# A change to a kernel

A Trainium2 kernel in raw Bass. Each change is traced through the code before it is run; then its result is given, and at the end why.

## The inputs

From the reference program:

~~~python
D_MODEL = 1024
BATCH = 1
SEQ = 2048
DEPTH = 2
GRID_W = 64
CTX_LEN = 256
HEAD_DIM = 64
N_Q_HEADS = 12
N_KV_HEADS = 4
Q_PER_KV = N_Q_HEADS // N_KV_HEADS
ATTN_W = N_Q_HEADS * HEAD_DIM
KV_W = N_KV_HEADS * HEAD_DIM
ROPE_THETA = 10000.0
ROPE_PAIRS = HEAD_DIM // 4
Q_BLOCK = 128
N_FGROUPS = 4
FGROUP_W = 64
FNET_W = N_FGROUPS * FGROUP_W
EVEN_MIX_W = ATTN_W + FNET_W
EVEN_IN_W = 2 * ATTN_W + 2 * KV_W + 2 * FNET_W
EVEN_SPLITS = [ATTN_W, 2 * ATTN_W, 2 * ATTN_W + KV_W, 2 * ATTN_W + 2 * KV_W, 2 * ATTN_W + 2 * KV_W + FNET_W]
MLSTM_HEADS = 4
MLSTM_HEAD_DIM = 256
MLSTM_W = MLSTM_HEADS * MLSTM_HEAD_DIM
CHUNK = 128
N_GATES = 4 * MLSTM_HEADS
ODD_IN_W = 5 * MLSTM_W + N_GATES
ODD_SPLITS = [MLSTM_W, 2 * MLSTM_W, 3 * MLSTM_W, 4 * MLSTM_W, 5 * MLSTM_W]
N_EVEN = (DEPTH + 1) // 2
N_ODD = DEPTH // 2
ALPHA = (2.0 * DEPTH) ** 0.25
BETA = (8.0 * DEPTH) ** -0.25
EPS = 1e-6
kernel_name = 'hybrid_gqa_fnet_mlstm_prefix_dit'
_drawn_inputs = setup_inputs
def setup_inputs(seed: int = 0) -> dict:
    key = jax.random.key(seed)
    ks = jax.random.split(key, 17)
    nrm = lambda k, shape, std: jax.random.normal(k, shape, jnp.float32) * std
    lin = jnp.linspace(3.0, 6.0, MLSTM_HEADS, dtype=jnp.float32)
    zer = jnp.zeros((MLSTM_HEADS,), jnp.float32)
    gate_base = jnp.concatenate([zer, lin, zer, lin])
    return {
        'x': nrm(ks[0], (BATCH, SEQ, D_MODEL), 1.0),
        'c': nrm(ks[1], (BATCH, D_MODEL), 1.0),
        'ctx': nrm(ks[2], (BATCH, CTX_LEN, D_MODEL), 1.0),
        'c_ctx': nrm(ks[3], (D_MODEL,), 1.0),
        'ada_w': nrm(ks[4], (DEPTH, D_MODEL, 3 * D_MODEL), 0.5 * D_MODEL ** -0.5),
        'ada_b': nrm(ks[5], (DEPTH, 3 * D_MODEL), 0.02),
        'post_ln_gain': 1.0 + nrm(ks[6], (DEPTH, D_MODEL), 0.02),
        'post_ln_bias': nrm(ks[7], (DEPTH, D_MODEL), 0.02),
        'even_w_in': nrm(ks[8], (N_EVEN, D_MODEL, EVEN_IN_W), D_MODEL ** -0.5),
        'even_q_gain': 1.0 + nrm(ks[9], (N_EVEN, HEAD_DIM), 0.02),
        'even_k_gain': 1.0 + nrm(ks[10], (N_EVEN, HEAD_DIM), 0.02),
        'even_f_gain': 1.0 + nrm(ks[11], (N_EVEN, N_FGROUPS, FGROUP_W), 0.02),
        'even_w_fmix': nrm(ks[12], (N_EVEN, N_FGROUPS, FGROUP_W, FGROUP_W), FGROUP_W ** -0.5),
        'even_w_out': nrm(ks[13], (N_EVEN, EVEN_MIX_W, D_MODEL), BETA * EVEN_MIX_W ** -0.5),
        'odd_w_in': nrm(ks[14], (N_ODD, D_MODEL, ODD_IN_W), D_MODEL ** -0.5),
        'odd_gate_bias': gate_base + nrm(ks[15], (N_ODD, N_GATES), 0.1),
        'odd_w_out': nrm(ks[16], (N_ODD, MLSTM_W, D_MODEL), BETA * MLSTM_W ** -0.5),
    }
def setup_inputs(seed=0):
    import zlib
    import numpy as np
    out = dict(_drawn_inputs(seed))
    spreads = {}
    factors = {'even_q_gain': 8.0, 'even_k_gain': 8.0, 'even_f_gain': 21.807}
    for name, (base, spread) in spreads.items():
        noise = np.random.default_rng([zlib.crc32(name.encode()), seed]).standard_normal(out[name].shape)
        drawn = base * np.exp(spread * noise) if base else spread * noise
        out[name] = __import__('jax').numpy.asarray(drawn.astype(out[name].dtype))
    for name, factor in factors.items():
        out[name] = (out[name] * factor).astype(out[name].dtype)
    return out
~~~

## The kernel

This version passes the check below. Parts that the changes do not touch are left out, as marked.

~~~python
from contextlib import ExitStack
import numpy as np
import concourse.bass as bass
from concourse import mybir
F32 = mybir.dt.float32
F32R = mybir.dt.float32r
ALU = mybir.AluOpType
ACT = mybir.ActivationFunctionType
AX = mybir.AxisListType
P = 128
D = 1024
KD = D // P
SEQ, CTX = 2048, 256
T = SEQ + CTX
NT = T // P
CT = CTX // P
LT = SEQ // P
GRID_W = 64
HD = 64
NQ, NKV = 12, 4
QPK = NQ // NKV
QW, KVW, FW = NQ * HD, NKV * HD, 256
# ... lines 23 to 25 left out
CH = 512
EPS = 1e-6
ALPHA = 4.0 ** 0.25
MASKED = 1e30
C_QK, C_V, C_U, C_GATE = 0, QW + KVW, QW + 2 * KVW, QW + 2 * KVW + FW
C1_K, C1_V, C1_Q, C1_GATE = (i * D for i in range(4))
VW = HD
class Memory:
    def __init__(self, nc):
        self.nc, self.stack, self.all, self.sems = nc, ExitStack(), ExitStack(), []
    def sb(self, name, shape, dt=F32):
        return self.stack.enter_context(self.nc.sbuf_tensor(name, shape, dt))
    def ps(self, name, shape=(P, 512)):
        return self.stack.enter_context(self.nc.psum_tensor(name, list(shape), F32))
    def sem(self, name, count=None):
        new = [self.nc.alloc_semaphore(name if count is None else f"{name}{i}") for i in range(count or 1)]
        self.sems += new
        return new[0] if count is None else new
# ... lines 44 to 55 left out
    def __init__(self, eng, sem, base=0):
        self.eng, self.sem, self.base, self.n = eng, sem, base, 0
# ... lines 58 to 62 left out
class Modulation:
# ... lines 64 to 68 left out
        self.wbuf, self.bias = m.sb(tag + "w", [P, nbuf, KD // 2, CH]), m.sb(tag + "bias", [1, 2, CH])
        self.rows, self.grow = m.sb(tag + "rows", [P, CH]), m.sb(tag + "grow", [2, CH])
        self.acc = [m.ps(tag + f"acc{i}") for i in range(nacc)]
        self.pcol, self.prow = m.ps(tag + "pcol"), m.ps(tag + "prow")
        self.ld, self.b_ld, self.const = m.sem(tag + "ld", nbuf), m.sem(tag + "b_ld", 2), m.sem(tag + "const")
        self.mm, self.out, self.col_mm, self.row_mm = (m.sem(tag + x) for x in ("mm", "acc_out", "col_mm", "row_mm"))
        self.row_out, self.stored, self.done = m.sem(tag + "row_out"), m.sem(tag + "stored"), m.sem(tag + "done")
    def load(self, eng, i):
# ... lines 77 to 79 left out
        src = self.a["ada_w"][l, h * 512:(h + 1) * 512, c * CH:(c + 1) * CH]
# ... lines 81 to 86 left out
    def products(self, pe, i):
        l, c, h = self.pieces[i]
        n = i // 2
        acc = self.acc[n % self.nacc]
        pe.wait_ge(self.ld[i % self.nbuf], 16 * (i // self.nbuf) + 16)
        if h == 0:
            pe.wait_ge(self.b_ld[n % 2], 16 * (n // 2) + 16)
            if n >= self.nacc:
                pe.wait_ge(self.out, n - self.nacc + 1)
            self.nc.tensor.matmul(acc[0:32, :], self.sel[0:1, 2:34], self.bias[:, n % 2, :], start=True, stop=False)
        for g in range(4):
            x = self.nc.tensor.matmul(acc[32 * g:32 * g + 32, :], self.sil[:, 4 * h + g, :], self.wbuf[:, i % self.nbuf, g, :],
                                      start=(h == 0 and g > 0), stop=(h == 1))
        x.then_inc(self.mm, 1)
# ... lines 101 to 117 left out
    def store(self, act, n):
        l, c = self.chunks[n]
        if self.turns[n]:
            return
        r = n - sum(self.turns[:n])
        act.wait_ge(self.row_mm, r + 1)
        act.wait_ge(self.stored, 16 * r)
        self.nc.scalar.activation(self.grow[:], self.prow[0:2, :], ACT.Copy).then_inc(self.row_out, 1)
        act.wait_ge(self.row_out, r + 1)
        act.dma_start(self.s["gates"][l, :, (c - 4) * CH:(c - 3) * CH], self.grow[:]).then_inc(self.stored, 16)
# ... lines 128 to 180 left out
def projections(nc, m, a, s, keep, layer):
# ... lines 182 to 191 left out
    K, RING, NST, NACC, PIECES, NX = len(steps), 2, 3, 3, 2, 3
    by_act = [c == 0 or (L0 and c >= GATED) for c, _ in steps]
    KP = KD // PIECES
# ... lines 195 to 202 left out
    half, eps, warm = m.sb(tag + "half", [P, 1]), m.sb(tag + "eps", [P, 1]), m.sb(tag + "warm", [P, 1])
    tp = [m.ps(tag + f"tp{i}", (P, 2, 512)) for i in range(2)]
# ... lines 205 to 216 left out
    ready, tr_done, hf_dve, hf_act = m.sem(tag + "ready"), m.sem(tag + "tr"), m.sem(tag + "hf_dve"), m.sem(tag + "hf_act")
    w_ld, w_hi, w_lo = m.sem(tag + "w_ld"), m.sem(tag + "w_hi"), m.sem(tag + "w_lo")
    hi_done, lo_done, mm_done = m.sem(tag + "hi"), m.sem(tag + "lo"), m.sem(tag + "mm")
    out_done, out_act, stored, warm_done = m.sem(tag + "out"), m.sem(tag + "out_act"), m.sem(tag + "stored", NST), m.sem(tag + "warm_d")
# ... lines 221 to 235 left out
    with nc.Block() as block:
# ... lines 237 to 261 left out
        def _(act):
            def load_w(j):
                c, i = divmod(j, PIECES)
                src = w_src[i * KP * P:(i + 1) * KP * P, c * CH:(c + 1) * CH].rearrange("(k p) n -> p k n", p=P)
# ... lines 266 to 271 left out
            def split_w(j):
                c, i = divmod(j, PIECES)
                part = slice(i * KP, (i + 1) * KP)
# ... lines 275 to 310 left out
            if not L0:
                act.wait_ge(g_ld, 48)
                nc.scalar.activation(by_tile(wg_hi), wg_st, ACT.Copy).then_inc(g_hi, 1)
            modulate(1)
            for k, (c, t) in enumerate(steps):
# ... lines 316 to 320 left out
                if by_act[k]:
                    act.wait_ge(mm_done, k + 1)
                    if k >= NST:
                        act.wait_ge(stored[k % NST], 16 * (k // NST))
                    nc.scalar.activation(stage[:, k % NST, :], acc[k % NACC][:], ACT.Silu if c else ACT.Copy).then_inc(out_act, 1)
                    if not L0:
# ... lines 327 to 329 left out
                        nc.scalar.activation(gst[:, t % 2, :], gacc[:, 0:P], ACT.Identity, bias=gbias[:]).then_inc(g_out, 1)
# ... lines 331 to 341 left out
        def _(pool):
            nc.gpsimd.memset(half[:], -0.5).then_inc(ready, 1)
            nc.gpsimd.memset(eps[:], EPS).then_inc(ready, 1)
            pool.wait_ge(ready, 2)
            def inverse_deviation(n):
                pool.wait_ge(var_done, n + 1)
                nc.gpsimd.tensor_tensor(rstd[:, n % 2, :], mv[:, n % 2, 1:2], eps[:], ALU.add).then_inc(ready, 1)
                pool.wait_ge(ready, n + 3)
                nc.gpsimd.tensor_tensor(rstd[:, n % 2, :], rstd[:, n % 2, :], half[:], ALU.pow).then_inc(rstd_done, 1)
            def low_w(j):
                c, i = divmod(j, PIECES)
                part = slice(i * KP, (i + 1) * KP)
                pool.wait_ge(w_ld, 16 * max(j, 1))
                pool.wait_ge(w_hi, max(j, 1))
                nc.gpsimd.tensor_tensor(wlo[:, c % 2, part, :], wst[:], whi[:, c % 2, part, :].bitcast(F32), ALU.subtract).then_inc(w_lo, 1)
# ... lines 357 to 359 left out
            if not L0:
                pool.wait_ge(g_ld, 48)
                pool.wait_ge(g_hi, 1)
                nc.gpsimd.tensor_tensor(by_tile(wg_lo), wg_st, by_tile(wg_hi).bitcast(F32), ALU.subtract).then_inc(g_lo, 1)
# ... lines 364 to 370 left out
        def _(dve):
# ... lines 372 to 383 left out
            def normalise(n):
                p = n % 2
                dve.wait_ge(rstd_done, n + 1)
                V.tensor_scalar(x[:, n % NX, :], x[:, n % NX, :], mv[:, p, 0:1], rstd[:, p, :], ALU.subtract, ALU.mult).then_inc(xn_done, 1)
            def modulate(n):
                staged_out(dve, n)
                dve.wait_ge(tr_done, n + 1)
                for k in range(KD // 2):
                    ins = V.tensor_scalar(hall[:, k, n, :], tp[n % 2][:, k // 4, (k % 4) * P:(k % 4 + 1) * P],
                                          mod[:, layer, 1, n, k:k + 1], mod[:, layer, 0, n, k:k + 1], ALU.mult, ALU.add)
                ins.then_inc(hf_dve, 1)
            def low(k):
                c, t = steps[k]
                dve.wait_ge(hi_done, k + 1)
                dve.wait_ge(hf_dve, t + 1)
                dve.wait_ge(hf_act, t + 1)
                V.tensor_tensor(h_lo[:, k % RING], hall[:, :, t, :], h_hi[:, k % RING].bitcast(F32), ALU.subtract).then_inc(lo_done, 1)
            def out_of_psum(k):
                c, t = steps[k]
                if by_act[k]:
                    return
                dve.wait_ge(mm_done, k + 1)
                if k >= NST:
                    dve.wait_ge(stored[k % NST], 16 * (k // NST))
                st = stage[:, k % NST, :]
                if c < GATED:
                    V.tensor_copy(st, acc[k % NACC][:]).then_inc(out_done, 1)
                else:
                    i = k - first_of[GATED]
                    dve.wait_ge(sg_done, i + 1)
                    V.tensor_tensor(st[:, NAR:], acc[k % NACC][:, NAR:], sg[:, NAR:], ALU.mult).then_inc(sgz_done, 1)
                    dve.wait_ge(sgz_done, i + 1)
                    V.tensor_tensor(st[:, 0:NAR], st[:, NAR:], sg[:, 0:NAR], ALU.mult).then_inc(out_done, 1)
# ... lines 417 to 425 left out
            V.tensor_tensor(wlo[:, 0, KP:KD, :], w1_st, whi[:, 0, KP:KD, :].bitcast(F32), ALU.subtract).then_inc(w1_lo, 1)
            modulate(1)
            normalise(2)
            for k, (c, t) in enumerate(steps):
# ... lines 430 to 437 left out
                out_of_psum(k)
        @block.tensor
        def _(pe):
            def turned(n):
                pe.wait_ge(xn_done, n + 1)
                if n >= 2:
                    pe.wait_ge(hf_dve, n - 1)
                    pe.wait_ge(hf_act, n - 1)
                for k in range(KD):
                    tr = nc.tensor.transpose(tp[n % 2][:, k // 4, (k % 4) * P:(k % 4 + 1) * P], x[:, n % NX, k * P:(k + 1) * P], keep["ident"][:])
                tr.then_inc(tr_done, 1)
            turned(0)
            turned(1)
            for k, (c, t) in enumerate(steps):
                if c == 0 and t + 2 < NT:
                    turned(t + 2)
                pe.wait_ge(lo_done, k + 1)
# ... lines 455 to 467 left out
                    for i in range(KD):
                        mm = split_mm(nc, gacc[:, 0:P], wg_hi[:, i, :], wg_lo[:, i, :], h_hi[:, r, i, :], h_lo[:, r, i, :], i == 0, i == KD - 1)
                    mm.then_inc(g_mm, 1)
    m.end()
def wait(eng, sem, base, n):
    if not (isinstance(n, int) and n <= 0):
        eng.wait_ge(sem, base + n)
def over_turns(eng, count, before, body, after=None):
    before()
    for p in range(2):
        body(p, p, 0)
    with eng.Fori(1, count // 2 - 1) as v:
        for p in range(2):
            body(2 * v + p, p, v)
    for p in range(2):
        body(count - 2 + p, p, count // 2 - 1)
    if after:
        after()
def tile(fn, count, n, p, v, step):
    q = (p + step) % 2
    w = v + (p + step - q) // 2
    if not isinstance(n, int) or 0 <= n + step < count:
# ... lines 490 to 533 stand in the diff
            mod.load(sp, 0)
# ... lines 535 to 709 stand in the diff
                    mod.products(pe, n)
                if n >= 2 and n % 2 == 0:
                    mod.fold(pe, n // 2 - 1)
def attention(nc, m, a, s, keep, kres, vres, tag, q0, nq, nb, nk):
    W = nq * P
    NP, NB = nk // 2, QPK * nb
    LAT = NP > 1
    TOTAL = NKV * NB
    RING, QB = 6, 2 if LAT else TOTAL
    U = 3 if LAT else 1
    C = NP // U
    spans = [(x, min(512, nk * P - x)) for x in range(0, nk * P, 512)]
    NS = len(spans)
    NX = nq * NS
    AHEAD = (2, 2, 2, 2, 2, 2, 2, 2, 0) if LAT else (0,)
    EXTRA = 2
    IN_DVE, IN_POOL = (0, 1, 3), (2, 5, 4, 6, 7, 8)
    qa, qb = m.sb(tag + "qa", [P, QB, W], F32R), m.sb(tag + "qb", [P, QB, W], F32R)
    qx = m.sb(tag + "qx", [P, QB, W], F32R) if LAT else qa
    e = m.sb(tag + "e", [P, RING, 2, W])
    mx = m.sb(tag + "mx", [P, NX])
# ... lines 731 to 736 left out
    st = [m.ps(tag + f"st{i}", (P, 2, 512)) for i in range(2)]
    slots = [m.ps(tag + f"sx{i}") for i in range(3)]
    acc = m.ps(tag + "acc")
# ... lines 740 to 743 left out
    x_ld, q_ld, row_ld = (m.sem(tag + x, QB) for x in ("x_ld", "q_ld", "row_ld"))
# ... lines 745 to 748 left out
    stored = m.sem(tag + "stored", 2)
    fixed = lambda n: isinstance(n, int)
    def over_blocks(eng, body):
# ... lines 752 to 755 left out
        V = NB // 2
        for g in range(NKV):
# ... lines 758 to 769 left out
    with nc.Block() as block:
        @block.sync
        def _(sp):
# ... lines 773 to 782 left out
            def row(n, p):
                sp.wait_ge(negm_done, n + 1)
                if fixed(n) and n == 0:
                    sp.wait_ge(zero_done, 1)
                for i in range(nq):
                    sp.dma_start(qb[HD:HD + 1, p, i * P:(i + 1) * P].bitcast(F32), negm[:, p, i:i + 1].bitcast(F32)).then_inc(row_ld[p], 16)
            def store(n, p):
                sp.wait_ge(o_done, n + 1)
                h = n // nb
                rows = bass.ds((q0 + (n % nb) * nq) * P, W)
                sp.dma_start(s["attn"][rows, bass.ds(h * HD, HD)].rearrange("(t p) d -> p t d", p=P), o[:, p % 2]).then_inc(stored[p % 2], 16)
# ... lines 794 to 797 left out
            row(0, 0)
            if not LAT:
                for n in range(1, TOTAL):
                    row(n, n)
            def body(g, n, p, v, nxt):
                more = LAT and not (fixed(n) and n + 2 >= TOTAL)
# ... lines 804 to 806 left out
                if LAT and nxt is not None:
                    row(n + 1, 1 - p)
                if not (fixed(n) and n == 0):
                    store(n - 1, prev_p(p, 1))
# ... lines 811 to 814 left out
            store(TOTAL - 1, TOTAL - 1)
            for i in range(2):
                sp.wait_ge(stored[i], 16 * (TOTAL // 2))
        @block.scalar
        def _(act):
            def weights(n, p, j):
                k = n * NP + j
                act.wait_ge(st_mm, k + 1)
                if not (fixed(k) and k < RING):
# ... lines 824 to 833 left out
            def out(n, p):
                act.wait_ge(pv_mm, (n + 1) * NP)
                if not (fixed(n) and n < 2):
                    act.wait_ge(fold_mm, n - 1)
                nc.scalar.activation(ot[:, p % 2, :], acc[:, 0:W], ACT.Copy).then_inc(ot_done, 1)
            def body(g, n, p, v, nxt):
                if not (fixed(n) and n == 0):
# ... lines 841 to 846 left out
        def _(pool):
            nc.gpsimd.memset(ones[:], 1.0).then_inc(ones_done, 1)
            def sums(n, p):
                pool.wait_ge(e_done, n * NP + 6)
                if not (fixed(n) and n == 0):
                    pool.wait_ge(asum_done, n)
                nc.gpsimd.tensor_tensor(acc_p[:], e[:, pair(p, 2)], e[:, pair(p, 5)], ALU.add).then_inc(add_p, 1)
                for i, j in enumerate(IN_POOL[2:]):
                    pool.wait_ge(e_done, n * NP + j + 1)
                    pool.wait_ge(add_p, n * 5 + i + 1)
                    nc.gpsimd.tensor_tensor(acc_p[:], acc_p[:], e[:, pair(p, j)], ALU.add).then_inc(add_p, 1)
                pool.wait_ge(add_d, n * 2 + 2)
                pool.wait_ge(add_p, n * 5 + 5)
                nc.gpsimd.tensor_tensor(acc_p[:], acc_p[:], acc_d[:], ALU.add).then_inc(comb_done, 1)
                pool.wait_ge(comb_done, n + 1)
                if not (fixed(n) and n < 2):
                    pool.wait_ge(fold_mm, n - 1)
                nc.gpsimd.tensor_tensor(asum[:, p % 2, :], acc_p[:, 0, :], acc_p[:, 1, :], ALU.add).then_inc(asum_done, 1)
            def body(g, n, p, v, nxt):
                if LAT:
                    sums(n, p)
# ... lines 868 to 870 left out
        def _(dve):
            V = nc.vector
            V.memset(qb[HD:P].bitcast(F32), 0.0).then_inc(zero_done, 1)
            def maxima(n, p, x):
                dve.wait_ge(sx_mm, n * NX + x + 1)
                if x == 0 and not (fixed(n) and n == 0):
                    dve.wait_ge(negm_done, n)
                V.tensor_reduce(mx[:, x:x + 1], slots[x % NSX][:, 0:spans[x % NS][1]], AX.X, ALU.max).then_inc(sx_max, 1)
            def bias(n, p, v):
                dve.wait_ge(sx_max, (n + 1) * NX)
                if not (fixed(n) and n < QB):
                    dve.wait_ge(row_ld[p], v * (16 * nq))
                V.tensor_reduce(negm[:, p, :], mx[:].rearrange("p (s c) -> p s c", s=nq), AX.X, ALU.max, negate=True).then_inc(negm_done, 1)
            def add(n, p, i):
# ... lines 885 to 933 left out
        def _(pe):
            mm = nc.tensor.matmul
            def high_scores(n, p, v, g, x):
# ... lines 937 to 942 left out
                lo, width = spans[x % NS]
                i = x // NS
                mm(slots[x % NSX][:, 0:width], qx[:, p, i * P:(i + 1) * P], kres[:, g, lo:lo + width], start=True, stop=True).then_inc(sx_mm, 1)
            def scores(g, n, p, v, j):
# ... lines 947 to 952 left out
                dst = st[(NP * p + j) % 2]
# ... lines 954 to 1021 left out
class OutWeights:
# ... lines 1023 to 1028 left out
        self.ld, self.hi, self.lo = (m.sem(self.tag + x) for x in ("ld", "hi", "lo"))
# ... lines 1030 to 1032 left out
    def high_part(self, act, k):
        act.wait_ge(self.ld, k * 16 + 16)
        self.nc.scalar.activation(self.whi[:, k, :], self.wst[:], ACT.Copy).then_inc(self.hi, 1)
    def low_part(self, pool, k):
        pool.wait_ge(self.hi, k + 1)
        self.nc.gpsimd.tensor_tensor(self.wlo[:, k, :], self.wst[:], self.whi[:, k, :].bitcast(F32), ALU.subtract).then_inc(self.lo, 1)
def fourier(nc, m, a, s, keep, out_weights):
# ... lines 1040 to 1049 left out
    pg, py, po = m.ps("fo_pg"), [m.ps(f"fo_py{i}") for i in range(2)], [m.ps(f"fo_po{i}") for i in range(2)]
    ld, chain, z_done = m.sem("fo_ld"), m.sem("fo_chain"), m.sem("fo_z_done")
    g_mm, g_done = m.sem("fo_g_mm"), m.sem("fo_g_done")
    y_mm, y_out, o_mm, o_out, stored = m.sem("fo_y_mm"), m.sem("fo_y_out"), m.sem("fo_o_mm"), m.sem("fo_o_out"), m.sem("fo_stored", 2)
    out_weights.signals(m)
    outs = [(j, R, r, (H + 1 + r if j == 0 else min(r, R - r)), j == 1 and r > H) for j, (_, R, _) in enumerate(jobs) for r in range(R)]
    with nc.Block() as block:
        @block.sync
        def _(sp):
# ... lines 1059 to 1065 left out
            for n, (j, R, r, _, _) in enumerate(outs):
                sp.wait_ge(o_out, n + 1)
                rows = s["four"][0:CTX] if j == 0 else s["four"][CTX:T]
# ... lines 1069 to 1117 left out
        def _(pe):
# ... lines 1119 to 1134 left out
            for n, (j, R, r, slot, conj) in enumerate(outs):
# ... lines 1136 to 1141 left out
                for h in range(2):
                    cols = slice(h * P, (h + 1) * P)
                    for c, terms in enumerate((((re, co), (im, si)), ((re, si), (nim, co)))):
                        if j == 0:
                            terms = terms[:1]
                        dst = py[n % 2][:, (2 * h + c) * P:(2 * h + c + 1) * P]
# ... lines 1148 to 1153 left out
def mixer_out(nc, m, a, s, keep, layer, out, out_weights):
# ... lines 1155 to 1169 left out
    eps, held = m.sb(tag + "eps", [P, 1]), m.sb(tag + "held", [P, 1])
    stats, mv, rstd, half = m.sb(tag + "stats", [P, 2, 6]), m.sb(tag + "mv", [P, 2]), m.sb(tag + "rstd", [P, 1]), m.sb(tag + "half", [P, 1])
    tp, acc = [m.ps(tag + f"tp{i}", (P, 2, 512)) for i in range(2)], [m.ps(tag + f"acc{i}", (P, 2, 512)) for i in range(2)]
    const = m.sem(tag + "const")
    in_ld, x_ld, y_done, x_used = m.sem(tag + "in_ld", 2), m.sem(tag + "x_ld", 2), m.sem(tag + "y_done", 2), m.sem(tag + "x_used", 2)
    tr_done, hi_done, lo_done = m.sem(tag + "tr"), m.sem(tag + "hi"), m.sem(tag + "lo")
    mm_done, chain, var_done, rstd_done = m.sem(tag + "mm"), m.sem(tag + "chain"), m.sem(tag + "var"), m.sem(tag + "rstd_d")
    nrm_done, fin_done, stored, ready, h_sum = m.sem(tag + "nrm"), m.sem(tag + "fin"), m.sem(tag + "stored", 2), m.sem(tag + "ready"), m.sem(tag + "hsum")
# ... lines 1178 to 1211 left out
            def high_part(n, p, v):
                act.wait_ge(tr_done, n + 1)
                if not (isinstance(n, int) and n < 2):
                    act.wait_ge(mm_done, n - 1)
                nc.scalar.activation(y_hi[:, p], tp[p][:].rearrange("p a (k n) -> p (a k) n", n=P), ACT.Copy).then_inc(hi_done, 1)
# ... lines 1217 to 1253 left out
            def sums(n, p, v):
                kind = (n * -1 + (NT + CT - 1)) // NT if L0 else 0
                c = Steps(dve, chain, n * K)
                dve.wait_ge(mm_done, n + 1)
                dve.wait_ge(const, 16 * (4 if L0 else 3))
                dve.wait_ge(nrm_done, n)
                nc.vector.tensor_tensor(r[:], acc[p][:].rearrange("p a n -> p (a n)"), gate[:, kind, :], ALU.mult).then_inc(acc_out, 1)
                dve.wait_ge(acc_out, n + 1)
                dve.wait_ge(x_ld[p], 16 * v + 16)
                nc.vector.scalar_tensor_tensor(r[:], x[:, p, :], ALPHA, r[:], ALU.mult, ALU.add).then_inc(x_used[p], 1)
                dve.wait_ge(x_used[p], v + 1)
                for h in range(2):
                    c.did(nc.vector.bn_stats(stats[:, h, :], r[:, h * 512:(h + 1) * 512]))
                c.wait()
                nc.vector.memset(held[:], 0.0)
                nc.vector.bn_aggr(mv[:], stats[:].rearrange("p a b -> p (a b)")).then_inc(var_done, 1)
# ... lines 1270 to 1284 left out
            def low_part(n, p, v):
                dve.wait_ge(hi_done, n + 1)
                nc.vector.tensor_tensor(y_lo[:, p], tp[p][:].rearrange("p a (k n) -> p (a k) n", n=P), y_hi[:, p].bitcast(F32), ALU.subtract).then_inc(lo_done, 1)
# ... lines 1288 to 1302 left out
            def products(n, p):
                pe.wait_ge(lo_done, n + 1)
                if not (isinstance(n, int) and n < 2):
                    pe.wait_ge(acc_out, n - 1)
                for h in range(2):
                    for k in range(KD):
                        mm = split_mm(nc, acc[p][:, h, :], y_hi[:, p, k, :], y_lo[:, p, k, :], whi[:, k, h * CH:(h + 1) * CH], wlo[:, k, h * CH:(h + 1) * CH], k == 0, k == KD - 1)
                mm.then_inc(mm_done, 1)
            def turned(n, p, v):
                pe.wait_ge(y_done[p], v + 1)
                if not (isinstance(n, int) and n < 2):
                    pe.wait_ge(lo_done, n - 1)
                for k in range(KD):
                    tr = nc.tensor.transpose(tp[p][:, k // 4, (k % 4) * P:(k % 4 + 1) * P], y[:, p, k * P:(k + 1) * P], keep["ident"][:])
                tr.then_inc(tr_done, 1)
# ... lines 1318 to 1322 left out
def gate_rows(nc, m, a, s, keep, cols, dec):
    HC, R, NQT = MH * NT, 36, 4
# ... lines 1325 to 1329 left out
    tp = [m.ps(f"gr_tp{i}") for i in range(2)]
    ld, ready, v_done, soft = m.sem("gr_ld"), m.sem("gr_ready"), m.sem("gr_v"), m.sem("gr_soft", 2)
    sums_done, small_ld, small_done, cols_ld = m.sem("gr_sums"), m.sem("gr_small_ld"), m.sem("gr_small"), m.sem("gr_cols_ld")
    arg_done, exp_done, tr_done = m.sem("gr_arg"), m.sem("gr_exp"), m.sem("gr_tr")
# ... lines 1334 to 1439 left out
                    tr = nc.tensor.transpose(tp[d][:, q * HC:(q + 1) * HC], t[:], keep["ident"][0:HC, 0:HC])
                tr.then_inc(tr_done, 1)
def mlstm(nc, m, a, s, keep, cols, dec, out_weights):
    VC, RING, NVW = MD + 2, 3, 3
# ... lines 1444 to 1456 left out
    tp = [tps[:, 0, :], tps[:, 1, :]]
    pup = m.ps("ml_pup", (P, 2, 512))
    pin, pst = [m.ps("ml_pin"), psc[0]], [m.ps("ml_pst"), psc[1]]
    const, ready = m.sem("ml_const"), m.sem("ml_ready")
    ld = [[m.sem(f"ml_ld{d}{p}") for p in range(2)] for d in range(2)]
    bound_done, tr_done, tr_out, sc_mm, sc_out = (m.sem("ml_" + x) for x in ("bound_d", "tr", "tr_out", "sc", "sc_out"))
# ... lines 1463 to 1465 left out
    stored = [m.sem(f"ml_stored{i}") for i in range(RING)]
# ... lines 1467 to 1470 left out
    NC, NU = len(ctx_units), len(units)
    fresh = [v < TURNS // 2 for v, *_ in units]
    before = [sum(fresh[:u]) for u in range(NU + 1)]
# ... lines 1474 to 1511 left out
            def store(g):
                v, p, d = groups[g]
                pool.wait_ge(h_done, (g + 1) * MH)
                rows = chunk(v, p, d) - CT
                pool.dma_start(s["h"][d, rows * P:(rows + 1) * P, :], h[:, g % RING, :]).then_inc(stored[g % RING], 16)
# ... lines 1517 to 1632 left out
            def turned(u):
                v, p, d, hh, c = units[u]
                pe.wait_ge(ld[d][p], 32 + 64 * (v + 1))
                if u >= 2:
                    pe.wait_ge(tr_out, u - 1)
                else:
                    pe.wait_ge(up_done, NC)
                for k, src in enumerate((qb, qb, kb, kb) if fresh[u] else (qb, qb)):
                    x = nc.tensor.transpose(tp[u % 2][:, k * P:(k + 1) * P], src[:, d, p, hh * MD + (k % 2) * P:hh * MD + (k % 2 + 1) * P], keep["ident"][:])
                x.then_inc(tr_done, 1)
# ... lines 1643 to 1702 left out
    for kind, row in ((0, 0), (1, 64), (2, 32), (3, 96)):
# ... lines 1704 to 1748 left out
    keep = {}
    for name, shape in (("mod", [P, 2, 2, NT, KD]), ("ident", [P, P])):
        keep[name] = m.all.enter_context(nc.sbuf_tensor("keep_" + name, shape, F32))
    modulation(nc, m, a, s, keep)
    projections(nc, m, a, s, keep, 0)
    kres, vres = m.sb("kres", [P, 2 * NKV, T], F32R), m.sb("vres", [P, NT, NKV, VW])
# ... lines 1755 to 1792 left out
~~~

## The check

Each version is built for the chip and then run in the instruction-level simulator with its race detector on. The run must end, and the outputs must be finite and agree with the reference within bounds. A version can fail by a data race, a semaphore race, a deadlock, NaN or inf, wrong values, a read of memory that it has not written, or a refusal by the build. The simulator fills memory that was never written with NaN and refuses most reads of bytes that still belong to an earlier tile.

## Change 1, to the kernel above

~~~diff
--- before.py
+++ after.py
@@ -490,44 +490,50 @@
         fn(n + step, q, w)
 def heads(nc, m, a, s, keep, kres, vres):
     NHD, NU, NR_RAW = NQ + NKV, FW // HD, 3
-    NS = NHD + NU
+    NS, ND, NPAIR = NHD + NU, NQ + 2 * NKV, NQ // 2
     SPLIT = ((0, NQ), (NQ, NHD))
     raw = m.sb("hd_raw", [P, NR_RAW, C_GATE])
     rope = m.sb("hd_rope", [P, NR_RAW, 2, 32])
     table = m.sb("hd_table", [P, 2, 2, 4, 32])
     sq = m.sb("hd_sq", [P, NS, HD])
-    ss, root, near, rs = m.sb("hd_ss", [P, NS]), m.sb("hd_root", [P, NS]), m.sb("hd_near", [P, NS]), m.sb("hd_rs", [P, 2, NS])
-    eps = m.sb("hd_eps", [P, 1])
-    px1, px2 = m.sb("hd_px1", [P, 2, NHD, 32]), m.sb("hd_px2", [P, 2, NHD, 32])
+    ss, rs = m.sb("hd_ss", [P, 2, NS]), m.sb("hd_rs", [P, 2, NS])
+    eps, half = m.sb("hd_eps", [P, NS]), m.sb("hd_half", [P, NS])
+    px = m.sb("hd_px", [P, 2, NHD, HD])
     turn = m.sb("hd_turn", [P, NHD, HD])
-    rot = m.sb("hd_rot", [P, 2, NHD, HD])
+    rot = m.sb("hd_rot", [P, 2, ND, HD])
     un = m.sb("hd_un", [P, 2, FW])
     g4, gf = m.sb("hd_g4", [P, 4, 32]), m.sb("hd_gf", [P, FW])
-    parts = m.sb("hd_parts", [P, 2, NQ + 2 * NKV, P], F32R)
-    qt = m.sb("hd_qt", [P, 2, NQ, P], F32R)
-    NGR = (NQ + 2 * NKV) // 4
-    tp = [m.ps(f"hd_tp{i}") for i in range(NGR)]
-    const, ld, v_ld = m.sem("hd_const"), m.sem("hd_ld", NR_RAW), m.sem("hd_v_ld")
-    near_done = m.sem("hd_near_done")
-    g_done, fixed_done, table_done = m.sem("hd_g"), m.sem("hd_fixed"), m.sem("hd_table_done")
-    sq_done, ss_done, root_done, rs_done = (m.sem("hd_" + x) for x in ("sq_done", "ss_done", "root_done", "rs_done"))
-    px1_done, px2_done, r1_done, r2_done = (m.sem("hd_" + x) for x in ("px1_done", "px2_done", "r1_done", "r2_done"))
-    rot_done, hi_done, lo_done = m.sem("hd_rot_done"), m.sem("hd_hi_done"), m.sem("hd_lo_done")
-    un_half, un_done, un_stored = m.sem("hd_un_half"), m.sem("hd_un_done"), m.sem("hd_un_stored", 2)
-    tr_done, tr_out, stored = m.sem("hd_tr", NGR), m.sem("hd_tr_out", NGR), m.sem("hd_stored", 2)
+    qhi, qlo = m.sb("hd_qhi", [P, 2, 2, NPAIR // 2, P], F32R), m.sb("hd_qlo", [P, 2, 2, NPAIR // 2, P], F32R)
+    rows = m.sb("hd_rows", [P, T // 2], F32R)
+    tq = [m.ps(f"hd_tq{i}", (P, 2, 512)) for i in range(2)]
+    tk = m.ps("hd_tk")
+    gain_ld, fgain_ld, ld, v_ld = m.sem("hd_gain_ld"), m.sem("hd_fgain_ld"), m.sem("hd_ld", NR_RAW), m.sem("hd_v_ld")
+    fixed_done, g_done, gf_done, table_done = (m.sem("hd_" + x) for x in ("fixed", "g", "gf", "table_done"))
+    sq_done, ss_done, eps_done, rs_done = (m.sem("hd_" + x) for x in ("sq_done", "ss_done", "eps_done", "rs_done"))
+    px_done, turn_done, rot_done, un_done = (m.sem("hd_" + x) for x in ("px_done", "turn_done", "rot_done", "un_done"))
+    tq_done, tk_done, qhi_done, khi_done = (m.sem("hd_" + x) for x in ("tq_done", "tk_done", "qhi_done", "khi_done"))
+    qlo_done, klo_done, rows_done, row_ld = (m.sem("hd_" + x) for x in ("qlo_done", "klo_done", "rows_done", "row_ld"))
+    stored, un_stored = m.sem("hd_stored", 2), m.sem("hd_un_stored", 2)
     mod = Modulation(nc, m, "hm_", a, s, [(0, 4), (0, 5)] + [(1, c) for c in range(6)], 2, 1)
     PIECES = len(mod.pieces)
+    three = lambda t: t[:, :, 0:NPAIR // 2 * P].rearrange("p b (i n) -> p b i n", n=P)
+    four = lambda t: t[:].rearrange("p (h n) -> p h n", n=P)
     with nc.Block() as block:
         @block.sync
         def _(sp):
             def load(n):
                 sp.dma_start(raw[:, n % NR_RAW, :], s["proj0"][n * P:(n + 1) * P, 0:C_GATE]).then_inc(ld[n % NR_RAW], 16)
                 sp.dma_start(rope[:, n % NR_RAW], a["rope"][n * P:(n + 1) * P]).then_inc(ld[n % NR_RAW], 16)
+            def store(n):
+                sp.wait_ge(qhi_done, n + 1)
+                sp.wait_ge(qlo_done, n + 1)
+                pairs = s["q"].rearrange("(i e) (w d) n -> e w d i n", e=2, w=2)
+                for e in range(2):
+                    for w, part in enumerate((qhi, qlo)):
+                        sp.dma_start(pairs[e, w, :, :, n * P:(n + 1) * P],
+                                     part[e * HD:(e + 1) * HD, n % 2].rearrange("p b i n -> p (b i) n").bitcast(F32)).then_inc(stored[n % 2], 16)
             load(0)
-            for i, c in enumerate((0, QW)):
-                sp.dma_start(g4[:, 2 * i:2 * i + 2, :], a["qk_gain"][:, c:c + HD].rearrange("o (i d) -> o i d", i=2).broadcast_to([P, 2, 32])).then_inc(const, 16)
             load(1)
-            sp.dma_start(gf[:], a["f_gain"].broadcast_to([P, FW])).then_inc(const, 16)
             load(2)
             sp.dma_start(mod.sel[:], a["mod_sel"]).then_inc(mod.const, 16)
             sp.dma_start(mod.sil[:], s["sil"]).then_inc(mod.const, 16)
@@ -535,175 +541,181 @@
             for n in range(NT):
                 if n + 1 < PIECES:
                     mod.load(sp, n + 1)
+                if n:
+                    store(n - 1)
                 if n + NR_RAW < NT:
-                    sp.wait_ge(sq_done, 2 * n + 2)
-                    sp.wait_ge(px1_done, 2 * n + 2)
-                    sp.wait_ge(px2_done, 2 * n + 2)
-                    sp.wait_ge(un_half, n + 1)
+                    sp.wait_ge(sq_done, n + 1)
+                    sp.wait_ge(px_done, 2 * n + 2)
+                    sp.wait_ge(un_done, NU * (n + 1))
                     sp.wait_ge(table_done, n + 1)
                     load(n + NR_RAW)
                 if n == 4:
+                    sp.wait_ge(rows_done, 2)
+                    for h in range(NKV):
+                        for i in range(2):
+                            sp.dma_start(kres[HD:P, NKV + h, i * (T // 2):(i + 1) * (T // 2)].bitcast(F32), rows[0:HD].bitcast(F32)).then_inc(row_ld, 16)
                     sp.dma_start(vres[:, :, :, 0:HD].rearrange("p t h d -> p t (h d)"), s["proj0"][:, C_V:C_U].rearrange("(t p) n -> p t n", p=P)).then_inc(v_ld, 16)
+            store(NT - 1)
             sp.wait_ge(v_ld, 16)
+            sp.wait_ge(row_ld, 32 * NKV)
+            for p in range(2):
+                sp.wait_ge(stored[p], 64 * (NT // 2))
         @block.scalar
         def _(act):
             def squares(n):
                 act.wait_ge(ld[n % NR_RAW], 32 * (n // NR_RAW) + 32)
                 if n:
                     act.wait_ge(ss_done, n)
-                nc.scalar.activation(sq[:, 0:NHD], raw[:, n % NR_RAW, 0:C_V].rearrange("p (h d) -> p h d", d=HD), ACT.Square).then_inc(sq_done, 1)
-                nc.scalar.activation(sq[:, NHD:], raw[:, n % NR_RAW, C_U:C_GATE].rearrange("p (h d) -> p h d", d=HD), ACT.Square).then_inc(sq_done, 1)
-            def high_part(n):
+                r = raw[:, n % NR_RAW, :]
+                nc.scalar.activation(sq[:, 0:NHD], r[:, 0:C_V].rearrange("p (h d) -> p h d", d=HD), ACT.Square)
+                nc.scalar.activation(sq[:, NHD:], r[:, C_U:C_GATE].rearrange("p (h d) -> p h d", d=HD), ACT.Square).then_inc(sq_done, 1)
+            def high_parts(n):
                 p = n % 2
-                act.wait_ge(rot_done, n + 1)
+                act.wait_ge(tq_done, n + 1)
                 if n >= 2:
-                    for g in range(NGR):
-                        act.wait_ge(tr_done[g], n - 1)
-                nc.scalar.activation(parts[:, p, 0:NHD, 0:HD], rot[:, p], ACT.Copy).then_inc(hi_done, 1)
-                nc.scalar.activation(parts[:, p, NQ:NHD, HD:P], rot[:, p, NQ:NHD, :], ACT.Copy).then_inc(hi_done, 1)
-            def out_of_psum(n):
-                p = n % 2
-                for g in range(NGR):
-                    act.wait_ge(tr_done[g], n + 1)
-                    if g == 0 and n >= 2:
-                        act.wait_ge(stored[p], 16 * (n // 2))
-                    src = tp[g][:].rearrange("p (h n) -> p h n", n=P)
-                    dst = qt[:, p, 4 * g:4 * g + 4, :] if g < 3 else kres[:, 4 * (g - 3):4 * (g - 3) + 4, n * P:(n + 1) * P]
-                    nc.scalar.activation(dst, src, ACT.Copy).then_inc(tr_out[g], 1)
-                for g in range(3):
-                    act.wait_ge(tr_out[g], n + 1)
-                act.dma_start(s["q"][:, :, n * P:(n + 1) * P].rearrange("h p n -> p h n"), qt[:, p].bitcast(F32)).then_inc(stored[p], 16)
-            def roots(n):
-                act.wait_ge(ss_done, n + 1)
-                if n:
-                    act.wait_ge(rs_done, n)
-                nc.scalar.activation(root[:], ss[:], ACT.Sqrt, bias=eps[:]).then_inc(root_done, 1)
-            act.wait_ge(fixed_done, 3)
+                    act.wait_ge(stored[p], 64 * (n // 2))
+                    act.wait_ge(qlo_done, n - 1)
+                nc.scalar.activation(qhi[:, p], three(tq[p]), ACT.Copy).then_inc(qhi_done, 1)
+                act.wait_ge(tk_done, n + 1)
+                nc.scalar.activation(kres[:, 0:NKV, n * P:(n + 1) * P], four(tk), ACT.Copy).then_inc(khi_done, 1)
+            for src, col, row in ((a["qk_gain"], 0, 0), (a["qk_gain"], QW, 2)):
+                act.dma_start(g4[:, row:row + 2, :], src[:, col:col + HD].rearrange("o (i d) -> o i d", i=2).broadcast_to([P, 2, 32])).then_inc(gain_ld, 16)
+            act.dma_start(gf[:], a["f_gain"].broadcast_to([P, FW])).then_inc(fgain_ld, 16)
             squares(0)
             for n in range(NT):
-                roots(n)
                 if n + 1 < NT:
                     squares(n + 1)
-                high_part(n)
                 if n:
-                    out_of_psum(n - 1)
+                    high_parts(n - 1)
                 if n >= 2 and n % 2 == 0:
                     mod.collect(act, n // 2 - 1)
                 if n >= 3 and n % 2:
                     mod.store(act, n // 2 - 1)
-            out_of_psum(NT - 1)
+            high_parts(NT - 1)
             mod.all_stored(act)
-            for p in range(2):
-                act.wait_ge(stored[p], 16 * (NT // 2))
         @block.gpsimd
         def _(pool):
             def tables(n):
                 pool.wait_ge(ld[n % NR_RAW], 32 * (n // NR_RAW) + 32)
                 if n >= 2:
-                    pool.wait_ge(px1_done, 2 * n - 2)
-                    pool.wait_ge(px2_done, 2 * n - 2)
+                    pool.wait_ge(px_done, 2 * n - 2)
                 nc.gpsimd.tensor_tensor(table[:, n % 2], rope[:, n % NR_RAW].unsqueeze(2).broadcast_to([P, 2, 4, 32]),
                                         g4[:].unsqueeze(1).broadcast_to([P, 2, 4, 32]), ALU.mult).then_inc(table_done, 1)
-            pool.wait_ge(const, 48)
-            pool.wait_ge(g_done, 3)
+            def norms(n):
+                p = n % 2
+                pool.wait_ge(ss_done, n + 1)
+                if n >= 2:
+                    pool.wait_ge(rot_done, 2 * n - 2)
+                    pool.wait_ge(un_done, NU * (n - 1))
+                nc.gpsimd.tensor_tensor(rs[:, p], ss[:, p], eps[:], ALU.add).then_inc(eps_done, 1)
+                pool.wait_ge(eps_done, n + 1)
+                nc.gpsimd.tensor_tensor(rs[:, p], rs[:, p], half[:], ALU.pow).then_inc(rs_done, 1)
+            def store_un(n):
+                pool.wait_ge(un_done, NU * (n + 1))
+                pool.dma_start(s["un"][n * P:(n + 1) * P, :], un[:, n % 2, :]).then_inc(un_stored[n % 2], 16)
+            pool.wait_ge(fixed_done, 2)
+            pool.wait_ge(g_done, 1)
             tables(0)
+            norms(0)
             for n in range(NT):
-                p = n % 2
-                pool.wait_ge(table_done, n + 1)
-                if n:
-                    pool.wait_ge(r1_done, n)
-                    pool.wait_ge(r2_done, n)
-                for i, (lo, hi) in enumerate(SPLIT):
-                    x2 = raw[:, n % NR_RAW, lo * HD:hi * HD].rearrange("p (h d) -> p h d", d=HD)[:, :, 32:64]
-                    nc.gpsimd.tensor_tensor(px2[:, :, lo:hi, :], x2.unsqueeze(1).broadcast_to([P, 2, hi - lo, 32]),
-                                            table[:, p, :, 2 * i + 1, :].unsqueeze(2).broadcast_to([P, 2, hi - lo, 32]), ALU.mult).then_inc(px2_done, 1)
                 if n + 1 < NT:
                     tables(n + 1)
-                pool.wait_ge(px1_done, 2 * n + 2)
-                pool.wait_ge(px2_done, 2 * n + 2)
-                if n:
-                    pool.wait_ge(rot_done, n)
-                nc.gpsimd.tensor_tensor(turn[:, :, 32:64], px1[:, 1], px2[:, 0], ALU.add).then_inc(r2_done, 1)
-                pool.wait_ge(rs_done, n + 1)
-                if n >= 2:
-                    pool.wait_ge(un_stored[p], 16 * (n // 2))
-                nc.gpsimd.tensor_tensor(un[:, p].rearrange("p (h d) -> p h d", d=HD), raw[:, n % NR_RAW, C_U:C_GATE].rearrange("p (h d) -> p h d", d=HD),
-                                        rs[:, p, NHD:].unsqueeze(2).broadcast_to([P, NU, HD]), ALU.mult).then_inc(un_half, 1)
-                pool.wait_ge(un_half, n + 1)
-                nc.gpsimd.tensor_tensor(un[:, p], un[:, p], gf[:], ALU.mult).then_inc(un_done, 1)
-                pool.wait_ge(un_done, n + 1)
-                pool.dma_start(s["un"][n * P:(n + 1) * P, :], un[:, p, :]).then_inc(un_stored[p], 16)
+                    norms(n + 1)
+                store_un(n)
             for p in range(2):
                 pool.wait_ge(un_stored[p], 16 * (NT // 2))
         @block.vector
         def _(dve):
             V = nc.vector
-            V.memset(parts[:, :, NHD:, HD:P].bitcast(F32), 0.0).then_inc(fixed_done, 1)
-            dve.wait_ge(fixed_done, 1)
-            V.memset(parts[:, :, NHD:, HD:HD + 1].bitcast(F32), 1.0).then_inc(fixed_done, 1)
             V.memset(eps[:], HD * EPS).then_inc(fixed_done, 1)
-            dve.wait_ge(const, 48)
-            V.tensor_scalar(g4[:, 0:2], g4[:, 0:2], 2.0, None, ALU.mult).then_inc(g_done, 1)
-            V.tensor_scalar(g4[:, 2:4], g4[:, 2:4], 2.0 * float(HD) ** 0.5, None, ALU.mult).then_inc(g_done, 1)
-            V.tensor_scalar(gf[:], gf[:], 2.0 * float(HD) ** 0.5, None, ALU.mult).then_inc(g_done, 1)
-            def low_part(n):
-                p = n % 2
-                dve.wait_ge(hi_done, 2 * n + 2)
-                V.tensor_tensor(parts[:, p, 0:NQ, HD:P], rot[:, p, 0:NQ, :], parts[:, p, 0:NQ, 0:HD].bitcast(F32), ALU.subtract).then_inc(lo_done, 1)
-                V.tensor_tensor(parts[:, p, NHD:, 0:HD], rot[:, p, NQ:NHD, :], parts[:, p, NQ:NHD, 0:HD].bitcast(F32), ALU.subtract).then_inc(lo_done, 1)
-            for n in range(NT):
+            V.memset(half[:], -0.5).then_inc(fixed_done, 1)
+            V.memset(rows[:].bitcast(F32), 0.0).then_inc(rows_done, 1)
+            dve.wait_ge(rows_done, 1)
+            V.memset(rows[0:1].bitcast(F32), 1.0).then_inc(rows_done, 1)
+            def products(n):
                 p = n % 2
                 dve.wait_ge(table_done, n + 1)
                 if n:
-                    dve.wait_ge(r1_done, n)
-                    dve.wait_ge(r2_done, n)
+                    dve.wait_ge(turn_done, 2 * n)
                 for i, (lo, hi) in enumerate(SPLIT):
-                    x1 = raw[:, n % NR_RAW, lo * HD:hi * HD].rearrange("p (h d) -> p h d", d=HD)[:, :, 0:32]
-                    V.tensor_tensor(px1[:, :, lo:hi, :], x1.unsqueeze(1).broadcast_to([P, 2, hi - lo, 32]),
-                                    table[:, p, :, 2 * i, :].unsqueeze(2).broadcast_to([P, 2, hi - lo, 32]), ALU.mult).then_inc(px1_done, 1)
-                dve.wait_ge(sq_done, 2 * n + 2)
+                    x = raw[:, n % NR_RAW, lo * HD:hi * HD].rearrange("p (h d) -> p h d", d=HD)
+                    V.tensor_tensor(px[:, :, lo:hi, :], x.unsqueeze(1).broadcast_to([P, 2, hi - lo, HD]),
+                                    table[:, p, :, 2 * i:2 * i + 2, :].rearrange("p c i d -> p c (i d)").unsqueeze(2).broadcast_to([P, 2, hi - lo, HD]),
+                                    ALU.mult).then_inc(px_done, 1)
+            def turned(n):
+                dve.wait_ge(px_done, 2 * n + 2)
                 if n:
-                    dve.wait_ge(root_done, n)
-                    dve.wait_ge(near_done, 3 * n)
-                V.tensor_reduce(ss[:], sq[:], AX.X, ALU.add).then_inc(ss_done, 1)
-                if n:
-                    low_part(n - 1)
-                dve.wait_ge(root_done, n + 1)
+                    dve.wait_ge(rot_done, 2 * n)
+                V.tensor_tensor(turn[:, :, 0:32], px[:, 0, :, 0:32], px[:, 1, :, 32:64], ALU.subtract).then_inc(turn_done, 1)
+                V.tensor_tensor(turn[:, :, 32:64], px[:, 0, :, 32:64], px[:, 1, :, 0:32], ALU.add).then_inc(turn_done, 1)
+            def sums(n):
+                dve.wait_ge(sq_done, n + 1)
                 if n >= 2:
-                    dve.wait_ge(rot_done, n - 1)
-                    dve.wait_ge(un_half, n - 1)
-                V.reciprocal(near[:], root[:]).then_inc(near_done, 1)
-                dve.wait_ge(near_done, 3 * n + 1)
-                V.scalar_tensor_tensor(near[:], ss[:], HD * EPS, near[:], ALU.add, ALU.mult).then_inc(near_done, 1)
-                dve.wait_ge(near_done, 3 * n + 2)
-                V.tensor_tensor(near[:], near[:], root[:], ALU.add).then_inc(near_done, 1)
-                dve.wait_ge(near_done, 3 * n + 3)
-                V.reciprocal(rs[:, p], near[:]).then_inc(rs_done, 1)
-                dve.wait_ge(px1_done, 2 * n + 2)
-                dve.wait_ge(px2_done, 2 * n + 2)
-                if n:
-                    dve.wait_ge(rot_done, n)
-                V.tensor_tensor(turn[:, :, 0:32], px1[:, 0], px2[:, 1], ALU.subtract).then_inc(r1_done, 1)
-                dve.wait_ge(r1_done, n + 1)
-                dve.wait_ge(r2_done, n + 1)
+                    dve.wait_ge(rs_done, n - 1)
+                V.tensor_reduce(ss[:, n % 2], sq[:], AX.X, ALU.add).then_inc(ss_done, 1)
+            def scaled(n):
+                p = n % 2
+                dve.wait_ge(turn_done, 2 * n + 2)
                 dve.wait_ge(rs_done, n + 1)
                 if n >= 2:
-                    dve.wait_ge(lo_done, 2 * n - 2)
-                V.tensor_tensor(rot[:, p], turn[:], rs[:, p, 0:NHD].unsqueeze(2).broadcast_to([P, NHD, HD]), ALU.mult).then_inc(rot_done, 1)
-            low_part(NT - 1)
+                    dve.wait_ge(tk_done, n - 1)
+                V.tensor_tensor(rot[:, p, 0:NQ], turn[:, 0:NQ], rs[:, p, 0:NQ].unsqueeze(2).broadcast_to([P, NQ, HD]), ALU.mult).then_inc(rot_done, 1)
+                V.tensor_tensor(rot[:, p, NQ:].rearrange("p (h e) d -> p h e d", e=2), turn[:, NQ:].unsqueeze(2).broadcast_to([P, NKV, 2, HD]),
+                                rs[:, p, NQ:NHD].unsqueeze(2).unsqueeze(3).broadcast_to([P, NKV, 2, HD]), ALU.mult).then_inc(rot_done, 1)
+            def normal(n):
+                p = n % 2
+                if n >= 2:
+                    dve.wait_ge(un_stored[p], 16 * (n // 2))
+                for i in range(NU):
+                    V.scalar_tensor_tensor(un[:, p, i * HD:(i + 1) * HD], raw[:, n % NR_RAW, C_U + i * HD:C_U + (i + 1) * HD],
+                                           rs[:, p, NHD + i:NHD + i + 1], gf[:, i * HD:(i + 1) * HD], ALU.mult, ALU.mult).then_inc(un_done, 1)
+            def low_parts(n):
+                p = n % 2
+                dve.wait_ge(qhi_done, n + 1)
+                if n >= 2:
+                    dve.wait_ge(stored[p], 64 * (n // 2))
+                V.tensor_tensor(qlo[:, p], three(tq[p]), qhi[:, p].bitcast(F32), ALU.subtract).then_inc(qlo_done, 1)
+                dve.wait_ge(khi_done, n + 1)
+                V.tensor_tensor(kres[0:HD, NKV:2 * NKV, n * P:(n + 1) * P], four(tk)[0:HD],
+                                kres[0:HD, 0:NKV, n * P:(n + 1) * P].bitcast(F32), ALU.subtract).then_inc(klo_done, 1)
+            dve.wait_ge(gain_ld, 32)
+            V.tensor_scalar(g4[:, 2:4], g4[:, 2:4], float(HD) ** 0.5, None, ALU.mult).then_inc(g_done, 1)
+            sums(0)
+            products(0)
+            turned(0)
+            dve.wait_ge(fgain_ld, 16)
+            V.tensor_scalar(gf[:], gf[:], float(HD) ** 0.5, None, ALU.mult).then_inc(gf_done, 1)
+            dve.wait_ge(gf_done, 1)
+            for n in range(NT):
+                if n:
+                    products(n)
+                    turned(n)
+                if n + 1 < NT:
+                    sums(n + 1)
+                if n:
+                    low_parts(n - 1)
+                scaled(n)
+                normal(n)
+            low_parts(NT - 1)
             mod.spread(dve, keep, 1)
         @block.tensor
         def _(pe):
-            pe.wait_ge(fixed_done, 3)
             for n in range(NT):
                 p = n % 2
-                pe.wait_ge(lo_done, 2 * n + 2)
-                for g in range(NGR):
-                    if n:
-                        pe.wait_ge(tr_out[g], n)
-                    for i in range(4):
-                        tr = nc.tensor.transpose(tp[g][:, i * P:(i + 1) * P], parts[:, p, 4 * g + i, :].bitcast(F32), keep["ident"][:])
-                    tr.then_inc(tr_done[g], 1)
+                pe.wait_ge(rot_done, 2 * n + 1)
+                if n >= 2:
+                    pe.wait_ge(qlo_done, n - 1)
+                    pe.wait_ge(qhi_done, n - 1)
+                for i in range(NPAIR):
+                    tr = nc.tensor.transpose(three(tq[p])[:, i // 3, i % 3, :], rot[:, p, 2 * i:2 * i + 2, :].rearrange("p h d -> p (h d)"), keep["ident"][:])
+                tr.then_inc(tq_done, 1)
+                pe.wait_ge(rot_done, 2 * n + 2)
+                if n:
+                    pe.wait_ge(klo_done, n)
+                    pe.wait_ge(khi_done, n)
+                for i in range(NKV):
+                    tr = nc.tensor.transpose(four(tk)[:, i, :], rot[:, p, NQ + 2 * i:NQ + 2 * i + 2, :].rearrange("p h d -> p (h d)"), keep["ident"][:])
+                tr.then_inc(tk_done, 1)
                 if n == 0:
                     pe.wait_ge(mod.const, 32)
                 if n < PIECES:
~~~

### Trace

1. Hunks in order.
 - Setup: `ss` gains two slots. `root`, `near`, `px1`, `px2`, `parts`, `qt` and the `tp` banks go. `px`, wider `rot`, `qhi`, `qlo`, `rows`, `half`, `tq` (2 × 2 banks) and `tk` (1 bank) arrive, with new semaphores.
 - sync: gain loads leave. `store(n)` (4 DMAs) arrives, `load` gets new guards, and `rows` is copied into `kres`.
 - scalar: `squares` has one increment; `high_parts` replaces `high_part`, `out_of_psum` and `roots`; gain loads move here.
 - gpsimd: `norms` (add, pow) and `store_un` arrive; `px2`, half of `turn` and the `un` product leave.
 - vector: `products`, `turned`, `sums`, `scaled`, `normal`, `low_parts`.
 - tensor: 6 q-pair and 4 duplicated-k transposes per tile.

2. PSUM space. `tq` takes 4 banks and `tk` 1. `Modulation(..., 2, 1)` takes `acc0`, `pcol` and `prow`, 3 banks. The total is 8 of 8. `three` uses 384 fp32 of each bank, 1536 bytes, so no transpose crosses a bank.

3. SBUF. Per partition, `parts` (20480) and `qt` (12288) leave, while `qhi` and `qlo` (6144 each) and `rows` (4608) arrive. `px` at 8192 equals the old pair, and `rot` grows by 2048. The net is a reduction, so space closes.

4. Rotation values. `table[:, p, :, 2*i:2*i+2, :]` merged to 64 columns gives cos·g and sin·g. `turn[:, :, 0:32]` = x1·g1·cos − x2·g2·sin, the old `px1[:, 0] - px2[:, 1]`. The second half is x2·g2·cos + x1·g1·sin, also the old formula. Operands keep three free dims.

5. Scale. Old `rs` was 1/(root + (ss+eps)/root), half the inverse root, offset by gains times 2. New `rs` is `(ss + HD*EPS)` to the power −0.5, and the gains lose their 2. q keeps factor 1; k and f keep sqrt(HD). Pool `ALU.pow` with two tensors already appears in `inverse_deviation`. Values agree.

6. Layout of q. Pair i places heads 2i and 2i+1 on partitions 0–63 and 64–127. `"(i e) (w d) n -> e w d i n"` sends half e to head 2i+e, and w=0 (`qhi`) to rows 0–63, w=1 (`qlo`) to rows 64–127. That matches the old `parts`, hi then lo. Source `[64,6,128]` meets destination `[64,6,128]`. Whether `s["q"]` accepts `.rearrange` without a slice depends on its left-out creation; nothing printed refuses it.

7. Layout of k. The old heads 0–3 had hi on both halves; `rot[:, p, NQ:]` duplicates each head, so `kres[:, 0:NKV]` agrees. The old lo blocks held lo below HD, a one at row HD, and zeros above. The new code writes lo to `kres[0:HD, NKV:]`, and the DMA from `rows[0:HD]` brings one at row HD and zeros. Two halves of 1152 cover T=2304 for four heads, so nothing stays unwritten. `rows_done` 2 precedes the DMA; 8 DMAs give 128 = `32 * NKV`.

8. First-use order of constants. `gain_ld` 32 precedes the `g4` scaling, and `tables(0)` waits `g_done` 1. `eps` and `half` give `fixed_done` 2, awaited by pool. `gf` is scaled after `fgain_ld` 16 and `gf_done` 1 is awaited before `normal(0)`. The removed `fixed_done` waits on scalar and tensor guarded `eps` and `parts`, which those engines no longer read.

9. Vector buffers. `products(n)` waits `turn_done` 2n, so `px` of tile n−1 has been consumed. `turned(n)` waits `rot_done` 2n. `scaled(n)` waits `tk_done` n−1, the end of tile n−2 on PE; the Trainium skill says matmuls complete in program order, so the tq transposes are finished too. For n=2 that is `tk_done` 1, tile 0.

10. `rs` and `ss`. `norms(2)` waits `rot_done` 2 and `un_done` 4: `scaled(0)` and all four products of `normal(0)`. `sums(2)` waits `rs_done` 1, after pool read `ss[:,0]`. The in-place pow waits `eps_done` n+1. Tile 17: `rot_done` 32 and `un_done` 64, both tile 15.

11. Could raw be overwritten early? `load(n+3)` waits `sq_done` n+1, `px_done` 2n+2, `un_done` 4(n+1) and `table_done` n+1, covering squares, products, u and rope. The first square has no increment, but the second follows on ScalarE, whose queue the Trainium skill calls strict FIFO; the shared final signal is placed last.

12. PSUM reuse and bank conflicts. PE at n≥2 waits `qlo_done` and `qhi_done` n−1, so both readers of `tq[p]` have finished tile n−2. `tk` waits `klo_done` and `khi_done` n. Vector reads `tq[p]` only after `qhi_done` n+1 and `tk` only after `khi_done` n+1, so ACT and DVE never meet in a bank. While ACT reads one `tq`, PE writes the other pair.

13. DMA counts. `store(0)` adds 64 to `stored[0]`. `high_parts(2)` and `low_parts(2)` wait 64; `store(2)` cannot be issued before both finish, so no later increment can fill the count. The last same-parity waits, at tiles 16 and 17, are 512; the final is 576, nine stores each. `un_stored[p]` works likewise with 16. `qhi` also waits `qlo_done` n−1.

14. Deadlock, first trips. Vector does `sums(0)`, products and turned 0. ACT squares(1) needs `ss_done` 1; vector `sums(1)` needs `sq_done` 2. Pool does tables(1), norms(1), then `store_un(0)`, while vector does `scaled(0)`, `normal(0)`. PE tile 0 runs; ACT trip 1 does squares(2), `high_parts(0)`; vector trip 1 does `sums(2)`, `low_parts(0)`; sync trip 1 releases `store(0)`.

15. Middle trip n=9. Vector `sums(10)` needs squares(10), whose load was issued on sync trip 7 after `store(6)` and `normal(7)`, both earlier. `low_parts(8)` needs ACT trip 9, which needs PE tile 8, resting on `scaled(8)`. PE tile 2's `mod.products` waits `out` 1 from `collect(0)` on ACT trip 2, which needs only PE tile 1. The omitted bodies of collect and fold keep their calling trips. No cycle appears.

16. Last trip. Vector ends with `low_parts(17)`, ACT with `high_parts(17)`, sync with `store(17)`; each needs only PE tile 17. `kres[0:HD, NKV:]` writes start at partition 0 with one PSUM and one SBUF input, so no quadrant mismatch arises.

17. Weighing. No fault was followed to a failure. The riskiest new access is the vector re-reading `tq[p]` after ACT while PE comes round again; `pe.wait_ge(qlo_done, n - 1)` closes it. The remaining doubt is build acceptance of the new views. The forecast is a pass.

Verdict before the run: it passes the check (chance of passing: 85 in 100).

### Result

The version passed the check. It also gave the right result on a Trainium2 chip.

## Why change 1 passed

A near version failed with a data race:

~~~text
RaceCondition: Serialization hazard (Pool instruction with Q7 core 4 writing SBUF partitions 64-79 then Pool instruction with Q7 core 0 writing SBUF partitions 64-79): the earlier instruction is Pool instruction #55 and engine Pool is only synchronized with Pool instructions through #54 when the current instruction issues; two Q7 cores both reading, or both writing, the same 16 SBUF partitions at the same time can corrupt data and hang the Pool engine (seen on trn2 hardware). Make the Pool engine wait for the earlier instruction's completion before it issues the current one.
Earlier instruction:
[cut]
~~~

From that version to this one (the hunks that bear on the fault; 3 others are left out):

~~~diff
--- before.py
+++ after.py
@@ -505,4 +505,5 @@
     g4, gf = m.sb("hd_g4", [P, 4, 32]), m.sb("hd_gf", [P, FW])
     qhi, qlo = m.sb("hd_qhi", [P, 2, 2, NPAIR // 2, P], F32R), m.sb("hd_qlo", [P, 2, 2, NPAIR // 2, P], F32R)
+    rows = m.sb("hd_rows", [P, T // 2], F32R)
     tq = [m.ps(f"hd_tq{i}", (P, 2, 512)) for i in range(2)]
     tk = m.ps("hd_tk")
@@ -550,7 +551,12 @@
                     load(n + NR_RAW)
                 if n == 4:
+                    sp.wait_ge(rows_done, 2)
+                    for h in range(NKV):
+                        for i in range(2):
+                            sp.dma_start(kres[HD:P, NKV + h, i * (T // 2):(i + 1) * (T // 2)].bitcast(F32), rows[0:HD].bitcast(F32)).then_inc(row_ld, 16)
                     sp.dma_start(vres[:, :, :, 0:HD].rearrange("p t h d -> p t (h d)"), s["proj0"][:, C_V:C_U].rearrange("(t p) n -> p t n", p=P)).then_inc(v_ld, 16)
             store(NT - 1)
             sp.wait_ge(v_ld, 16)
+            sp.wait_ge(row_ld, 32 * NKV)
             for p in range(2):
                 sp.wait_ge(stored[p], 64 * (NT // 2))
@@ -607,12 +613,9 @@
             def store_un(n):
                 pool.wait_ge(un_done, NU * (n + 1))
-                pool.dma_start(s["un"][n * P:(n + 1) * P, :], un[:, n % 2, :]).then_inc(un_stored, 16)
+                pool.dma_start(s["un"][n * P:(n + 1) * P, :], un[:, n % 2, :]).then_inc(un_stored[n % 2], 16)
             pool.wait_ge(fixed_done, 2)
             pool.wait_ge(g_done, 1)
             tables(0)
             norms(0)
-            nc.gpsimd.memset(kres[HD:P, NKV:2 * NKV, :].bitcast(F32), 0.0).then_inc(rows_done, 1)
-            pool.wait_ge(rows_done, 1)
-            nc.gpsimd.memset(kres[HD:HD + 1, NKV:2 * NKV, :].bitcast(F32), 1.0).then_inc(rows_done, 1)
             for n in range(NT):
                 if n + 1 < NT:
@@ -626,4 +630,7 @@
             V.memset(eps[:], HD * EPS).then_inc(fixed_done, 1)
             V.memset(half[:], -0.5).then_inc(fixed_done, 1)
+            V.memset(rows[:].bitcast(F32), 0.0).then_inc(rows_done, 1)
+            dve.wait_ge(rows_done, 1)
+            V.memset(rows[0:1].bitcast(F32), 1.0).then_inc(rows_done, 1)
             def products(n):
                 p = n % 2
@@ -670,5 +677,4 @@
                 V.tensor_tensor(qlo[:, p], three(tq[p]), qhi[:, p].bitcast(F32), ALU.subtract).then_inc(qlo_done, 1)
                 dve.wait_ge(khi_done, n + 1)
-                dve.wait_ge(rows_done, 2)
                 V.tensor_tensor(kres[0:HD, NKV:2 * NKV, n * P:(n + 1) * P], four(tk)[0:HD],
                                 kres[0:HD, 0:NKV, n * P:(n + 1) * P].bitcast(F32), ALU.subtract).then_inc(klo_done, 1)
~~~

The easiest place to break was the constant block of `kres`, partitions 64 to 127 of its low heads. The near version built it on Pool with `nc.gpsimd.memset(kres[HD:P, NKV:2 * NKV, :].bitcast(F32), 0.0)`, directly after `norms(0)`. That start is 64, so core 0 takes 64-79. The `pow` before it writes `rs` from start 0, so core 4 takes 64-79. The `pow` is likely #55: the add before it is covered by `pool.wait_ge(eps_done, n + 1)`, matching "synchronized with Pool instructions through #54", and nothing waited for `rs_done` before the memset. The deciding rule is the message's: two Q7 cores both reading, or both writing, the same 16 partitions need a completion wait, although the tensors differ.

Here the vector engine fills `rows` from partition 0, ordered by `dve.wait_ge(rows_done, 1)`. After `sp.wait_ge(rows_done, 2)`, DMAs copy `rows[0:HD]` into `kres[HD:P, ...]`. The printed Pool compute of `heads`, in `tables` and `norms`, all starts at partition 0, so each core keeps the same partitions. `sp.wait_ge(row_ld, 32 * NKV)` covers all 8 copies. The vector engine writes only `kres[0:HD, ...]`, so its wait on `rows_done` could go.

The trace in hindsight. The forecast was right, but no step examined Pool start partitions, the risk that the near version exposes. Step 7 checked the moved constants: contents, coverage and 128 = `32 * NKV`; steps 9 to 13 closed buffer reuse.

Step 15 is false in "which needs only PE tile 1": ACT trip 2 first runs `squares(3)`, which waits for `ld[0]` 64 and `ss_done` 3. Step 16 is false in "each needs only PE tile 17": `store(17)` waits for `qhi_done` 18 and `qlo_done` 18, and `high_parts(17)` also for `stored[1]` 512 and `qlo_done` 16.

Steps 2 and 15 rested on left-out parts of `Modulation`. The result settles the doubt about `s["q"].rearrange` and the views.

To carry over. When a change adds or moves a Pool compute instruction whose operand starts at a partition other than 0, check that Pool waits for the completion of its preceding instruction, even when the two touch different tensors.
